# A change to a kernel

A Trainium2 kernel in raw Bass. Each change is traced through the code before it is run; then its result is given, and at the end why.

## The inputs

From the reference program:

~~~python
D_MODEL = 1024
BATCH = 1
SEQ = 256
DEPTH = 1
BRANCH_W = D_MODEL // 2
POOL_WINDOWS = (2, 4, 8, 16)
N_POOL_GROUPS = len(POOL_WINDOWS)
POOL_GROUP_W = BRANCH_W // N_POOL_GROUPS
DILATED_GROUPS = ((128, 1), (512, 4), (2048, 16))
N_ATT_GROUPS = len(DILATED_GROUPS)
HEAD_DIM = 64
HEADS_PER_GROUP = BRANCH_W // HEAD_DIM
N_ATT_HEADS = N_ATT_GROUPS * HEADS_PER_GROUP
QKV_W = N_ATT_HEADS * HEAD_DIM
Q_BLOCK = 128
NUM_BUCKETS = 32
MAX_DISTANCE = 1024
IN_W = 2 * BRANCH_W + 3 * QKV_W + BRANCH_W + 2 * D_MODEL
RMS_EPS = 1e-6
NEG_INF = -1e30
DEPTH_2 = 2
N_MIXERS = 2
N_CONV_LAYERS = (DEPTH_2 + N_MIXERS - 1) // N_MIXERS
N_ATTN_LAYERS = DEPTH_2 // N_MIXERS
CONV_WIDTH = 3
N_HEADS = 16
N_KV_HEADS = 4
HEAD_DIM_2 = D_MODEL // N_HEADS
GROUP = N_HEADS // N_KV_HEADS
WINDOW = 128
BLOCK = 128
NEG_INF_2 = -1e30
N_BUCKETS = 32
MAX_DISTANCE_2 = 128
PEER_HEADS = 8
N_KEYS = 128
N_EXPERTS = N_KEYS * N_KEYS
PEER_TOPK = 16
QUERY_DIM = 256
SUB_DIM = QUERY_DIM // 2
def setup_inputs(seed=0):
    out = dict(first_inputs(seed))
    for name, value in second_inputs(seed + 1).items():
        if name != "x":
            out[name + "_2"] = value
    return out
def setup_inputs(seed=0):
    import zlib
    import numpy as np
    out = dict(_drawn_inputs(seed))
    spreads = {}
    factors = {'b_gate': 8.0,
     'attn_norm_g_2': 8.0,
     'attn_sink_2': 8.0,
     'rel_bias_2': 8.0,
     'ffn_norm_g_2': 8.0,
     'peer_w_q_2': 3.716,
     'peer_subkeys_2': 3.732,
     'peer_u_2': 4.127,
     'peer_v_2': 3.7,
     'final_norm_g_2': 2.873}
    for name, (base, spread) in spreads.items():
        noise = np.random.default_rng([zlib.crc32(name.encode()), seed]).standard_normal(out[name].shape)
        drawn = base * np.exp(spread * noise) if base else spread * noise
        out[name] = __import__('jax').numpy.asarray(drawn.astype(out[name].dtype))
    for name, factor in factors.items():
        out[name] = (out[name] * factor).astype(out[name].dtype)
    return out
~~~

## The kernel

This version passes the check below. Parts that the changes do not touch are left out, as marked.

~~~python
from contextlib import ExitStack
import numpy as np
import concourse.bass as bass
from concourse import mybir
F32 = mybir.dt.float32
U32 = mybir.dt.uint32
ALU = mybir.AluOpType
ACT = mybir.ActivationFunctionType
AX_X = mybir.AxisListType.X
P = 128
SEQ = 256
D = 1024
TILES = SEQ // P
KC = D // P
# ... lines 15 to 17 left out
LOWEST = -3e38
UP = 2.0 ** 26
GUESS = float(0x5f3759df + 2 ** 30)
NEWTON = (3.0, 12.0, 768.0)
# ... lines 22 to 26 left out
HD = 64
# ... lines 28 to 37 left out
PEER_HEADS = 8
# ... lines 39 to 41 left out
UNITS = PEER_HEADS * TILES
GROUP = 2
RING = 8
RING_GROUPS = RING // GROUP
# ... lines 46 to 52 stand in the diff
QUERY_FILLS = (((0, 10), (1, 11), (2, 10)), ((0, 12), (2, 12), (1, 14)))
FREED_BY = {(0, 10): ("queries", 6), (1, 11): ("queries", 7), (2, 10): ("queries", 8),
            (0, 11): ("q2", 3), (2, 11): ("q2", 4), (1, 12): ("kv2", 4)}
KV_FILL, Q_FILLS, OUT_FILL = (1, 12), ((0, 11), (2, 11)), (1, 13)
MIXER_FILLS = (((0, 7), (1, 7)), ((1, 10), (2, 9)))
PARTS = ((0, 0), (0, 0), (1, 0), (2, 0), (3, 0), (0, 1), (1, 1), (2, 1), (3, 1))
NPARTS = len(PARTS)
PART_SLOTS = {2: (1, 2, 4, 5), 3: (15, 18, 19, 20), 4: (27, 29, 31, 33), 5: (42, 44, 46, 48), 6: (52, 54, 56, 58),
              7: (62, 64, 66, 68), 8: (71, 73, 75, 77)}
OUT_SLOTS = (7, 8, 9, 11, 12, 13, 16, 17)
QUERY_AT = {n: (part, m) for part, at_groups in PART_SLOTS.items() for m, n in enumerate(at_groups)}
QUERIES_OUT_AT = {at_groups[-1] + 1: part for part, at_groups in PART_SLOTS.items()}
KEYS_AT = {at_groups[-1] + 2: part for part, at_groups in PART_SLOTS.items()}
SCORES_OUT_AT = {at_groups[-1] + 3: part for part, at_groups in PART_SLOTS.items()}
RESIDUAL_AT, ROOT_AT, SCALED_AT, TURN_AT, TURNED_ACT_AT, TURNED_DVE_AT, CLEAR_AT = 29, 31, 33, 36, 37, 37, 40
TURN2_AT, TURNED2_AT, KV2_AT, KV2_OUT_AT, Q2_AT, Q2_OUT_AT = 83, 85, (86, 87, 89, 90), 92, ((94, 96, 98, 100), (103,)), 101
NORMS = [(0, 0), (0, 1), (1, 0), (2, 0), (1, 1), (2, 1), (3, 0), (3, 1), (4, 0), (4, 1), (5, 0), (5, 1), (6, 0), (6, 1)]
def landed_value(b, use):
    return 16 * sum(FILLS[b][:use + 1])
def done_value(b, use):
    return sum(1 for u in range(use + 1) if (b, u) not in FREED_BY)
def pair_value(layer, n, i=0):
    return layer * (UNITS * UNIT_GROUPS + SINGLES) + n + max(0, n - (UNITS * UNIT_GROUPS - SINGLES)) + i + 1
def step(norm, tile):
    return NORMS.index((norm, tile)) + 1
# ... lines 78 to 91 left out
def constants():
# ... lines 93 to 95 left out
    for g in range(POOL_GROUPS):
        half = 1 << g
        count = np.minimum(pos + half - 1, SEQ - 1) - np.maximum(pos - half, 0) + 1
# ... lines 99 to 101 left out
def build(nc, A, out):
    with ExitStack() as ctx:
        def sb(name, shape, dt=F32):
            return ctx.enter_context(nc.sbuf_tensor(name, shape, dt))
        def sem(name):
            return ctx.enter_context(nc.semaphore(name))
        bias_rows1 = nc.dram_tensor("bias_rows1", [HEADS1, ROWS1], F32)
        bias_rows2 = nc.dram_tensor("bias_rows2", [HEADS2, REL], F32)
        ps = [ctx.enter_context(nc.psum_tensor(f"ps{i}", [P, 1024], F32)) for i in range(4)]
        psA, psB, psC, psD = ps
        wbuf = sb("wbuf", [P, 3, KC, 512])
        x = sb("x", [P, TILES, D])
        xn = sb("xn", [P, TILES, D])
        hT = sb("hT", [P, KC, SEQ])
        gain_row = sb("gain_row", [P, D])
        pf = sb("pf", [P, PF_ALL])
# ... lines 118 to 123 left out
        rinv = sb("rinv", [P, TILES])
# ... lines 125 to 129 left out
        def at(first, *shape):
            n = int(np.prod(shape))
            v = arena[:, first:first + n]
            if len(shape) == 2:
                v = v.rearrange("p (a b) -> p a b", a=shape[0])
            elif len(shape) == 3:
                v = v.rearrange("p (a b c) -> p a b c", a=shape[0], b=shape[1])
            return v
# ... lines 138 to 173 left out
        cT = at(7688, KC, SEQ)
# ... lines 175 to 201 left out
        qT = at(18464, KC, SEQ)
        kT2 = at(20512, 2, SEQ)
        v2 = at(21024, TILES, 256)
        probT2 = at(21536, 2, 4 * P)
        prob2 = at(26368, 3, 2, BIAS2)
        zeros = at(28544, P)
        x_loaded = [sem(f"x_loaded{t}") for t in range(TILES)]
        const_loaded = sem("const_loaded")
        ident_loaded = sem("ident_loaded")
        param_loaded = sem("param_loaded")
        sinks_loaded = sem("sinks_loaded")
        rb_cleared = sem("rb_cleared")
        rb_loaded = sem("rb_loaded")
        pads_zero = sem("pads_zero")
        zeros_ready = sem("zeros_ready")
        rows_done = sem("rows_done")
        rows_copied = sem("rows_copied")
        rows_stored = sem("rows_stored")
        hank0_loaded = sem("hank0_loaded")
        hank4_loaded = sem("hank4_loaded")
# ... lines 222 to 230 left out
        gain_loaded = sem("gain_loaded")
# ... lines 232 to 240 left out
        xn_done = sem("xn_done")
# ... lines 242 to 287 left out
        scores_ready = sem("scores_ready")
# ... lines 289 to 313 left out
        def part_views(layer, part):
# ... lines 315 to 317 left out
            if part < 2 and layer:
                products, keyed = psA[:, 0:512], psA[:, 512:1024]
            else:
                products, keyed = psC[:, buf * 512:(buf + 1) * 512], psD[:, buf * 512:(buf + 1) * 512]
# ... lines 322 to 327 left out
        def _(sp):
# ... lines 329 to 331 left out
            sp.dma_start(pf[:], A["pf"]).then_inc(param_loaded, 16)
            def load_heads(i, b, first):
                sp.wait_ge(chunk_done[b], ONE + i)
                for g in range(NG):
                    at_col = i * P + first + g * 512
                    to = first_landed[g] if i == 0 and b == 0 else w_landed[b]
                    sp.dma_start(wbuf[:, b, :, g * P:(g + 1) * P], w_in[:, :, at_col:at_col + P]).then_inc(to, 16)
# ... lines 339 to 347 left out
            def load(b, use, src):
                if (b, use - 1) in FREED_BY:
                    reader, count = FREED_BY[b, use - 1]
                    sp.wait_ge({"queries": queries_done, "q2": q2_done, "kv2": kv2_done}[reader], count)
                else:
                    sp.wait_ge(chunk_done[b], ONE + done_value(b, use - 1))
                sp.dma_start(wbuf[:, b], src).then_inc(w_landed[b], 16)
# ... lines 355 to 371 left out
            sp.wait_ge(xn_done, step(1, 1))
            sp.dma_start(subk, A["subk"][0].rearrange("p (c n) -> p c n", c=16)).then_inc(subk_loaded, 16)
            sp.dma_start(gain_row[:], A["ffn_norm_g_2"][0].partition_broadcast(P)).then_inc(gain_loaded, 16)
# ... lines 375 to 388 left out
            sp.wait_ge(xn_done, step(3, 1))
            sp.dma_start(gain_row[:], A["ffn_norm_g_2"][1].partition_broadcast(P)).then_inc(gain_loaded, 16)
# ... lines 391 to 400 left out
            sp.wait_ge(xn_done, step(5, 1))
            sp.dma_start(gain_row[:], A["final_norm_g_2"].partition_broadcast(P)).then_inc(gain_loaded, 16)
            sp.wait_ge(xn_done, step(6, 0))
            sp.dma_start(out[0:P], xn[:, 0]).then_inc(out_stored, 16)
            sp.wait_ge(xn_half, 2)
            sp.dma_start(out[P:2 * P, 0:512], xn[:, 1, 0:512]).then_inc(out_stored, 16)
            sp.wait_ge(xn_done, step(6, 1))
            sp.dma_start(out[P:2 * P, 512:D], xn[:, 1, 512:D]).then_inc(out_stored, 16)
            sp.wait_ge(out_stored, 48)
        @block.gpsimd
        def _(pool):
# ... lines 412 to 436 left out
            def gathers(layer):
# ... lines 438 to 442 left out
                for unit in range(UNITS * layer, UNITS * (layer + 1)):
                    pool.wait_ge(expert_ready, unit + layer + (1 if unit == UNITS * layer else 2))
                    for g in range(UNIT_GROUPS):
                        if unit == UNITS * layer and g == UNIT_GROUPS // 2:
                            pool.wait_ge(expert_ready, unit + layer + 2)
                        if unit == UNITS and g == RING_GROUPS - 1:
                            pool.wait_ge(max2_done, 2 * HEADS2)
                        for e in range(g * GROUP, (g + 1) * GROUP):
                            pool.wait_ge(ring_free, unit * TOPK + e + 1)
# ... lines 452 to 461 left out
        def _(act):
            def norm(k, t):
                nc.scalar.activation(xn[:, t], x[:, t], ACT.Square, accum_out=sumsq[:, t:t + 1]).then_inc(sumsq_done, 1)
            def norm_in_halves(layer):
                act.wait_ge(x_half, layer + 1)
                nc.scalar.activation(xn[:, 1, 0:512], x[:, 1, 0:512], ACT.Square, accum_out=small[:, 56:57]).then_inc(sumsq_half, 1)
                act.wait_ge(x_added, (6, 10)[layer])
                nc.scalar.activation(xn[:, 1, 512:D], x[:, 1, 512:D], ACT.Square, accum_out=sumsq[:, 1:2]).then_inc(sumsq_done, 1)
            def turned_out(n, t, gain):
                act.wait_ge(tile_turned, 2 * n + t + 1)
                src, to = tile_columns(n, t), slice(t * P, (t + 1) * P)
                into = hT if n else raw
                if gain is None:
                    last = nc.scalar.activation(into[:, 0:4, to], src[:, 0:4], ACT.Copy)
                else:
                    for c in range(4):
                        last = nc.scalar.activation(into[:, c, to], src[:, c], ACT.Copy, scale=pf[:, gain + c:gain + c + 1])
                last.then_inc(tile_turned_act, 1)
# ... lines 480 to 487 left out
            nc.scalar.activation(row1[0:HEADS1, :], psC[0:HEADS1, 0:ROWS1], ACT.Copy).then_inc(rows_copied, 1)
            nc.scalar.activation(row2[0:HEADS2], psD[0:HEADS2, 0:REL], ACT.Copy).then_inc(rows_copied, 1)
            for i in range(PAIRS1):
                if i:
                    act.wait_ge(chunk_done[0], ONE + i + 1)
                    act.wait_ge(sc1_done, 4 * i)
                    nc.scalar.activation(q1.rearrange("p g (r a) -> p g r a", r=CLASSES),
                                         by_class(psA[:, 0:NG * SEQ].rearrange("p (g t) -> p g t", g=NG)), ACT.Copy,
                                         scale=HD ** -0.5).then_inc(q1_copied, 1)
# ... lines 497 to 510 left out
                halves = psB[:].rearrange("p (t c) -> p t c", t=TILES)
# ... lines 512 to 514 left out
                nc.scalar.activation(v1[upper, :, 2 * P:3 * P], halves[upper, :, P:2 * P], ACT.Copy).then_inc(v1_copied, 1)
            for n, (b, src, dst) in enumerate(((1, psB, sig_a), (2, psC, sig_b))):
                act.wait_ge(chunk_done[b], ONE + 5)
                nc.scalar.activation(dst, src[:], ACT.Sigmoid).then_inc(sig_done, 1)
# ... lines 519 to 527 left out
            for t in range(TILES):
                act.wait_ge(x_added, t + 1)
                norm(1, t)
                act.wait_ge(xn_done, step(1, t))
                norm(2, t)
                turned_out(1, t, PF_CONV)
            for j in range(2):
# ... lines 535 to 537 left out
                nc.scalar.activation(gate_c, (psB, psD)[j][:], ACT.Copy).then_inc(gc_copied, 1)
            def softmax_exp(unit):
                act.wait_ge(topk_done, unit + (ONE + 1))
                nc.scalar.activation(gate_e, sel_v, ACT.Exp, bias=small[:, 8:9], accum_out=small[:, 9:10]).then_inc(gate_exp, 1)
            def queries_out(layer, part):
# ... lines 543 to 546 left out
                    act.wait_ge(keys_done, q - 1)
                nc.scalar.activation(turned, products, ACT.Copy).then_inc(pq_copied, 1)
            def scores_out(layer, part):
# ... lines 550 to 556 stand in the diff
                nc.scalar.activation(kT2[:, :, to], psA[:, 0:2 * P].rearrange("p (c t) -> p c t", c=2), ACT.Copy).then_inc(k2_copied, 1)
            def values_out(t):
                act.wait_ge(kv2_done, 2 * t + 2)
                nc.scalar.activation(v2[:, t], psA[:, 512:768], ACT.Copy).then_inc(v2_copied, 1)
            def peer(layer):
                base = UNITS * layer
                def mix(unit, g):
                    n = (unit - base) * UNIT_GROUPS + g
                    b, e0 = unit % 2, g * GROUP
# ... lines 566 to 568 left out
                    if g == 0:
                        act.wait_ge(gate_ready, unit + 1)
# ... lines 571 to 574 left out
                    act.wait_ge(ring_free, unit * TOPK + e0 + GROUP)
                    for e in range(e0, e0 + GROUP):
                        nc.scalar.activation(diag[:, e % RING], ident, ACT.Copy, scale=coef[:, b, e:e + 1]).then_inc(diag_done, 1)
# ... lines 578 to 582 left out
                def mix_single(unit, e):
# ... lines 584 to 588 left out
                    act.wait_ge(ring_free, unit * TOPK + e + 1)
                    nc.scalar.activation(diag[:, e % RING], gate_diag[:, e - (TOPK - SINGLES * GROUP)], ACT.Copy, scale=act_e[:, b, e:e + 1])\
                        .then_inc(diag_done, 1)
                for n in range(UNITS * UNIT_GROUPS):
# ... lines 593 to 608 left out
                    if n == TURNED_ACT_AT:
                        turned_out((2, 4)[layer], 1, None)
                    if v == PEER_HEADS and g == 5:
                        act.wait_ge(x_added, (5, 9)[layer])
                        norm((4, 6)[layer], 0)
                    if layer == 0 and n == TURNED2_AT:
                        turned_out(3, 0, PF_ATT)
                    if layer == 0 and n == KV2_OUT_AT:
                        keys_out(0)
                        values_out(0)
                norm_in_halves(layer)
# ... lines 620 to 627 stand in the diff
            softmax_exp(0)
            queries_out(0, 2)
            scores_out(0, 2)
            peer(0)
            turned_out(3, 1, PF_ATT)
            keys_out(1)
            def attend(t):
                def copy_probs(n):
# ... lines 636 to 638 left out
                    nc.scalar.activation(probT2[:, n % 2], psD[:, 0:512], ACT.Copy).then_inc(probT2_copied, 1)
                def exp(n, a):
                    at_col = 2 * (n % 4) + a
                    act.wait_ge(max2_done, 2 * n + a + 1)
                    nc.scalar.activation(prob2[:, n % 3, a], prob2[:, n % 3, a], ACT.Exp, scale=-1.0,
                                         bias=small[:, 16 + at_col:17 + at_col],
                                         accum_out=small[:, 24 + at_col:25 + at_col]).then_inc(exp2_done, 1)
                for p in range(8 + 2):
# ... lines 647 to 649 left out
                        values_out(1)
                    if p < 8:
                        exp(8 * t + p, 0)
# ... lines 653 to 660 stand in the diff
            softmax_exp(UNITS)
            attend(1)
            peer(1)
        @block.tensor
        def _(pe):
            mm = nc.tensor.matmul
            def turn(n, t, src, halves=False):
                for c in range(KC):
                    if halves and c == KC // 2:
                        pe.wait_ge(xn_done, step(4, 1))
                    last = nc.tensor.transpose(tile_columns(n, t)[:, c], src[:, t, c * P:(c + 1) * P], ident)
                last.then_inc(tile_turned, 1)
            def turned_in(n, t):
                pe.wait_ge(tile_turned_act, 2 * n + t + 1)
                pe.wait_ge(tile_turned_dve, 2 * n + t + 1)
            def tile_product(dst, b, m, t):
                for k in range(KC):
# ... lines 678 to 691 stand in the diff
                    last.then_inc(mixer_out, 1)
            def columns(dst, b, use, src=hT, k0=0, k1=KC, count=True):
                pe.wait_ge(w_landed[b], landed_value(b, use))
                for m in range(4):
                    for k in range(k0, k1):
                        last = mm(dst[:, m * SEQ:(m + 1) * SEQ], wbuf[:, b, k, m * P:(m + 1) * P], src[:, k - k0],
                                  start=(k == k0), stop=(k == k1 - 1))
                if count:
                    last.then_inc(chunk_done[b], 1)
            pe.wait_ge(ones_ready, 1)
            for _ in range(16):
                mm(psD[:, 0:P], ones, ones, start=True, stop=True)
# ... lines 704 to 716 left out
            def first_queries():
                for g in range(NG):
# ... lines 719 to 722 left out
                    if g == 1:
                        pe.wait_ge(xn_done, step(0, 1))
# ... lines 725 to 761 left out
            def times_v(i, u):
# ... lines 763 to 765 left out
                for kt in range(2):
                    mm(out_of, probT1[:, u, kt], v1[:, kt, a * HD:a * HD + HD], start=(kt == 0), stop=False,
                       skip_group_check=True)
                for r in range(2):
                    last = mm(out_of[r * CLASS:(r + 1) * CLASS], probT1[:, u, 2, r * CLASS:(r + 1) * CLASS],
                              v1[:, t, (1 + r) * P + a * HD:(1 + r) * P + a * HD + HD], start=False, stop=True,
                              skip_group_check=True)
# ... lines 773 to 852 left out
            pe.wait_ge(xn_done, step(2, 0))
# ... lines 854 to 858 left out
            pe.wait_ge(xn_done, step(2, 1))
# ... lines 860 to 881 left out
            def queries(layer, part, m):
# ... lines 883 to 886 left out
                first, count = (2 * part, 2) if part < 2 else (0, 4)
# ... lines 888 to 892 left out
                return last, m == first + count - 1
            def keys(layer, part):
                c, t = PARTS[part]
                q = NPARTS * layer + part
                _, turned, keyed, _ = part_views(layer, part)
                first, count = (2 * part, 2) if part < 2 else (0, 4)
                pe.wait_ge(pq_copied, q + 1)
                if q > 1:
                    pe.wait_ge(scores_ready, q if part == 1 else q - 1)
                elif q:
                    pe.wait_ge(scores_ready, q)
                pe.wait_ge(subk_loaded, 16 * (layer + 1))
                for m in range(count):
                    last = mm(keyed[:, m], turned[:, m], subk[:, 4 * c + first + m], start=True, stop=True)
                last.then_inc(keys_done, 1)
            def clear(t):
                pe.wait_ge(zeros_ready, 1)
                for j in range(2):
                    mm(ps[t][:, j * 512:(j + 1) * 512], zeros, xn[:, 0, 0:512], start=True, stop=False, skip_group_check=True)
            def tile_keys(t, c):
                b = KV_FILL[0]
                last = None
                for k in range(KC):
                    last = mm(psA[:, c * P:(c + 1) * P], wbuf[:, b, k, c * P:(c + 1) * P], hT[:, k, t * P:(t + 1) * P],
# ... lines 917 to 919 left out
            def tile_values(t, first=0, end=KC):
                b = KV_FILL[0]
                for k in range(first, end):
                    last = mm(psA[:, 512:768], hT[:, k, t * P:(t + 1) * P], wbuf[:, b, k, 256:512], start=(k == 0), stop=(k == KC - 1))
                if end == KC:
                    last.then_inc(kv2_done, 1)
            def tile_queries(dst, t, c, j, first=0, end=KC):
                b, use = Q_FILLS[c]
                pe.wait_ge(w_landed[b], landed_value(b, use))
                for k in range(first, end):
                    last = mm(dst[:, j * P:(j + 1) * P], wbuf[:, b, k, j * P:(j + 1) * P], hT[:, k, t * P:(t + 1) * P], start=(k == 0), stop=(k == KC - 1))
                if j == 3 and end == KC:
                    last.then_inc(q2_done, 1)
            def out_step(t, j, p):
# ... lines 934 to 937 left out
                return mm(ps[t][:, j * 512:(j + 1) * 512], hT[:, p, t * P:(t + 1) * P], w[:, p], start=(p == 0), stop=(p == KC - 1),
                          skip_group_check=True)
            def attend(t):
                def scores_of(n):
# ... lines 942 to 944 left out
                    for a in range(2):
                        rows = slice(a * HD, (a + 1) * HD)
                        last = mm(bank2(n, a)[:, 0:SEQ], qT[rows, p, t * P:(t + 1) * P], kT2[rows, p // 4], start=True, stop=True,
                                  skip_group_check=True)
# ... lines 949 to 957 left out
                def times_v(n):
# ... lines 959 to 961 left out
                    for a in range(2):
                        kv = 2 * (n % 8 // 4) + a
                        for kt in range(2):
                            last = mm(psD[a * HD:(a + 1) * HD, 512:512 + P], v2[:, kt, kv * HD:(kv + 1) * HD],
                                      probT2[:, n % 2, (2 * a + kt) * P:(2 * a + kt + 1) * P], start=(kt == 0), stop=(kt == 1),
                                      skip_group_check=True)
# ... lines 968 to 988 left out
            def peer(layer):
                base = UNITS * layer
                def weighted(unit, t, g):
                    n = unit * UNIT_GROUPS + g
                    for e in range(g * GROUP, (g + 1) * GROUP):
                        pe.wait_ge(diag_done, unit * TOPK + e + 1)
                        for s in range(2):
                            last = mm(ps[t][:, s * 512:(s + 1) * 512], diag[:, e % RING],
                                      ring[:, e % RING, D + s * 512:D + (s + 1) * 512],
                                      start=False, stop=False, skip_group_check=True)
                            if n - base * UNIT_GROUPS == UNITS * UNIT_GROUPS - 1 and e == TOPK - 1 and s == 0:
                                last.then_inc(out_half, 1)
                        last.then_inc(ring_free, 1)
                for n in range(UNITS * UNIT_GROUPS):
                    v, g = n // UNIT_GROUPS, n % UNIT_GROUPS
                    weighted(base + v, v // PEER_HEADS, g)
                    if n in QUERY_AT and (layer or QUERY_AT[n][0] > 2):
                        if QUERY_AT[n] == (5, 0):
                            turned_in((2, 4)[layer], 1)
# ... lines 1008 to 1010 left out
                    if layer and n in OUT_SLOTS:
                        j, first = OUT_SLOTS.index(n) // 4, OUT_SLOTS.index(n) % 4 * 2
# ... lines 1013 to 1017 left out
                        out_step(1, j, first)
                        last = out_step(1, j, first + 1)
                        if first == 6:
                            last.then_inc(out2_done if j else chunk_done[OUT_FILL[0]], 1)
                    if n == TURN_AT:
                        pe.wait_ge(x_added, (4, 8)[layer])
                        pe.wait_ge(xn_done, step(3 + 2 * layer, 1))
                        turn((2, 4)[layer], 1, xn)
                    if n == CLEAR_AT:
                        turned_in((2, 4)[layer], 1)
                        clear(1)
                    if layer == 0:
                        if n == TURN2_AT:
                            pe.wait_ge(xn_done, step(4, 0))
                            turn(3, 0, xn)
                        if n == KV2_AT[0]:
                            pe.wait_ge(w_landed[KV_FILL[0]], landed_value(*KV_FILL))
                            turned_in(3, 0)
# ... lines 1036 to 1041 left out
                        for c in range(2):
                            if n in Q2_AT[c]:
                                tile_queries(psC[:, c * 512:(c + 1) * 512], 0, c, Q2_AT[c].index(n))
            def query_part(layer, part, m):
                last, ends = queries(layer, part, m)
                if ends:
# ... lines 1048 to 1061 stand in the diff
            clear(0)
            keys(0, 1)
            for m in range(4):
                query_part(0, 2, m)
            keys(0, 2)
            peer(0)
            for j in (1, 2):
                tile_queries(psC[:, 512:1024], 0, 1, j)
            tile_queries(psC[:, 512:1024], 0, 1, 3, 0, 2)
            pe.wait_ge(xn_half, 1)
            turn(3, 1, xn, halves=True)
            tile_queries(psC[:, 512:1024], 0, 1, 3, 2, KC)
            turned_in(3, 1)
            pe.wait_ge(v2_copied, 1)
            tile_keys(1, 0)
            tile_keys(1, 1)
            pe.wait_ge(edges_zero, 1)
            pe.wait_ge(q2_copied, 2)
# ... lines 1080 to 1095 stand in the diff
            query_part(1, 1, 3)
            keys(1, 1)
            pe.wait_ge(q2_copied, 4)
            attend(1)
            pe.wait_ge(att2_copied, 16)
            pe.wait_ge(scores_ready, NPARTS + 2)
            clear(0)
            peer(1)
        @block.vector
        def _(dve):
            class Chain:
                first, n = 0, 0
                def link(self, ins):
                    self.n += 1
                    ins.then_inc(dve_step, 1)
                    dve.wait_ge(dve_step, self.first + self.n)
                def loop(self, i, per):
                    self.before, self.first, self.n, self.per = self.first + self.n, i * per + (self.first + self.n), 0, per
                def end(self, times):
                    assert self.n == self.per, self.n
                    self.first, self.n = self.before + times * self.per, 0
            chain = Chain()
            link = chain.link
            def root_of(k, t, halves=None):
                m, y, z = meansq[:, t:t + 1], root[:, t:t + 1], rinv[:, t:t + 1]
                if halves is None:
                    dve.wait_ge(sumsq_done, step(k, t))
                    link(nc.vector.tensor_scalar(m, sumsq[:, t:t + 1], -UP / D, -UP * EPS, ALU.mult, ALU.add))
                else:
                    dve.wait_ge(sumsq_half, halves + 1)
                    link(nc.vector.tensor_scalar(small[:, 57:58], small[:, 56:57], -UP / D, -UP * EPS, ALU.mult, ALU.add))
                    dve.wait_ge(sumsq_done, step(k, t))
# ... lines 1128 to 1131 left out
                for n, three in enumerate(NEWTON):
                    to = z if n == len(NEWTON) - 1 else y
                    link(nc.vector.scalar_tensor_tensor(out=z, in0=y, scalar=m, in1=y, op0=ALU.mult, op1=ALU.mult))
                    link(nc.vector.scalar_tensor_tensor(out=to, in0=z, scalar=three, in1=y, op0=ALU.add, op1=ALU.mult))
            def scaled(t, gains, dst, halves=None):
                z = rinv[:, t:t + 1]
                if dst is None:
                    nc.vector.tensor_scalar(row_diag[:, t], ident, z, None, ALU.mult).then_inc(xn_done, 1)
                    return
                if gains is not None:
                    dve.wait_ge(gain_loaded, 16 * gains)
                for part in (slice(0, D),) if halves is None else (slice(0, 512), slice(512, D)):
                    if gains is None:
                        last = nc.vector.tensor_scalar(dst[:, t, part], x[:, t, part], z, None, ALU.mult)
                    else:
                        last = nc.vector.scalar_tensor_tensor(out=dst[:, t, part], in0=x[:, t, part], scalar=z, in1=gain_row[:, part],
                                                              op0=ALU.mult, op1=ALU.mult)
                    if part.stop < D:
                        last.then_inc(xn_half, 1)
                last.then_inc(xn_done, 1)
            def norm(k, t, gains, dst, halves=None):
                root_of(k, t, halves)
                scaled(t, gains, dst, halves)
            def turned_out(n, t, gain):
                dve.wait_ge(tile_turned, 2 * n + t + 1)
                src, to = tile_columns(n, t), slice(t * P, (t + 1) * P)
# ... lines 1158 to 1163 stand in the diff
                last.then_inc(tile_turned_dve, 1)
            def residual(n, t):
                if t == 0:
                    dve.wait_ge(mixer_out, n + 1)
                elif n < 2:
# ... lines 1169 to 1173 left out
                nc.vector.tensor_tensor(x[:, t], ps[t][:], x[:, t], ALU.add).then_inc(x_added, 1)
# ... lines 1175 to 1185 left out
            nc.vector.tensor_tensor(hT[:], raw, root_row.unsqueeze(1).to_broadcast([P, KC, SEQ]), ALU.mult).then_inc(hT_scaled, 1)
# ... lines 1187 to 1207 left out
            def row_max(i, u):
                t, a = u // 2, u % 2
                dve.wait_ge(sc1_done, 4 * i + 2 * t + 2)
                nc.vector.tensor_tensor_reduce(out=bank1(u)[:, 0:ATT1], in0=bank1(u)[:, 0:ATT1], in1=bias1[:, t, 2 * i + a],
                                               scale=-1.0, scalar=-LOWEST, op0=ALU.add, op1=ALU.min,
# ... lines 1213 to 1219 left out
            def output(i, u):
# ... lines 1221 to 1223 left out
                nc.vector.tensor_scalar(att1[:, t, i * P + a * HD:i * P + a * HD + HD], bank1(u)[:, ATT1:ATT1 + HD],
                                        small[:, 10 + u:11 + u], None, ALU.mult).then_inc(att1_done, 1)
# ... lines 1226 to 1234 left out
            for i in range(PAIRS1):
                if i:
                    attended(i - 1, psA)
                for u in range(4):
                    row_max(i, u)
            nc.vector.memset(zeros, 0.0).then_inc(zeros_ready, 1)
            attended(PAIRS1 - 1, psB)
            dve.wait_ge(pads_zero, 1)
            dve.wait_ge(chunk_done[0], ONE + 5)
            link(nc.vector.tensor_copy(uT[:, :, PAD:PAD + SEQ], psA[:].rearrange("p (g t) -> p g t", g=4)))
            def window(dst, src, g, lo, hi, shift):
                left = 1 if shift == 0 else shift
                link(nc.vector.tensor_tensor(dst[:, g:4, PAD + lo:PAD + hi], src[:, g:4, PAD + lo - left:PAD + hi - left],
                                             src[:, g:4, PAD + lo + shift:PAD + hi + shift], ALU.add))
# ... lines 1249 to 1253 left out
            for g in range(4):
                last = nc.vector.tensor_tensor(pooled[:, g], sums[g][:, g, PAD:PAD + SEQ], inv_count[:, g], ALU.mult)
# ... lines 1256 to 1258 left out
            nc.vector.tensor_tensor(gate_a, psB[:], sig_a, ALU.mult).then_inc(gates_done, 1)
            dve.wait_ge(sig_done, 2)
            nc.vector.tensor_tensor(gate_b, psC[:], sig_b, ALU.mult).then_inc(gates_done, 1)
            dve.wait_ge(gates_done, 2)
            dve.wait_ge(att1_turned, 1)
            nc.vector.tensor_tensor(ybT.rearrange("p m (a q) -> p m a q", q=CLASSES),
                                    psD[:].rearrange("p (m q a) -> p m a q", m=4, q=CLASSES),
                                    gate_b.rearrange("p (m a q) -> p m a q", m=4, q=CLASSES), ALU.mult).then_inc(yb_done, 1)
# ... lines 1267 to 1280 left out
            for t in range(TILES):
                residual(0, t)
                norm(1, t, 1, x)
                dve.wait_ge(xn_done, step(1, t))
# ... lines 1285 to 1305 left out
            def peer(layer, attend=None):
# ... lines 1307 to 1334 left out
                def topk_pairs():
                    top16(lambda p, r: sel_v[:, 8 * r:8 * r + 8], lambda p, r: sel_p[:, 8 * r:8 * r + 8], lambda p: cand, 1)
                    nc.vector.tensor_scalar(small[:, 8:9], sel_v[:, 0:1], -1.0, None, ALU.mult).then_inc(topk_done, 1)
# ... lines 1338 to 1358 left out
                def first_largest():
                    nc.vector.tensor_scalar(small[:, 8:9], sel_v[:, 0:1], -1.0, None, ALU.mult).then_inc(topk_done, 1)
# ... lines 1361 to 1367 left out
                def topk_experts(v):
                    unit = base + v
# ... lines 1370 to 1375 left out
                    if v > 1 or layer:
                        dve.wait_ge(ring_free, RING + (unit - 1) * TOPK)
                    nc.vector.tensor_tensor(expert[:, unit % 2], key_ij[:, 0], key_ij[:, 1], ALU.add).then_inc(expert_ready, 1)
                def gates(v):
                    unit = base + v
                    dve.wait_ge(gate_exp, unit + 1)
                    link(nc.vector.reciprocal(small[:, 14:15], small[:, 9:10]))
                    nc.vector.tensor_scalar(gate[:, unit % 2], gate_e, small[:, 14:15], None, ALU.mult).then_inc(gate_ready, 1)
                def dots(v, g):
                    unit = base + v
                    for e in range(g * GROUP, (g + 1) * GROUP):
                        dve.wait_ge(landed[e % RING], 16 * (unit * (TOPK // RING) + e // RING + 1))
                        last = nc.vector.tensor_tensor_reduce(out=ring[:, e % RING, 0:D], in0=xn[:, v // PEER_HEADS],
                                                              in1=ring[:, e % RING, 0:D], scale=1.0, scalar=0.0,
                                                              op0=ALU.mult, op1=ALU.add,
                                                              accum_out=dot[:, unit % 2, e:e + 1])
# ... lines 1392 to 1394 left out
                def tile_out():
                    dve.wait_ge(ring_free, RING + TOPK * (base + PEER_HEADS))
                    nc.vector.tensor_tensor(x[:, 0], psA[:], x[:, 0], ALU.add).then_inc(x_added, 1)
                base = UNITS * layer
                def scores_of(v):
                    head, t = v % PEER_HEADS, v // PEER_HEADS
                    part = head if v < 2 else PARTS.index((head // 2, t))
# ... lines 1402 to 1411 stand in the diff
                if layer:
# ... lines 1413 to 1421 stand in the diff
                for n in range(UNITS * UNIT_GROUPS):
                    v, g = n // UNIT_GROUPS, n % UNIT_GROUPS
# ... lines 1424 to 1462 left out
            def queries2_out(t, c, src):
                dve.wait_ge(q2_done, 2 * t + c + 1)
                rows = src[:, c * 512:(c + 1) * 512].rearrange("p (j t) -> p j t", j=4)
                nc.vector.tensor_scalar(qT[:, 4 * c:4 * c + 4, t * P:(t + 1) * P], rows[:, :, ::-1], HD ** -0.5, None, ALU.mult)\
                    .then_inc(q2_copied, 1)
            def attend(t):
# ... lines 1469 to 1478 left out
                def normalise(n):
                    first = 2 * (n % 4)
# ... lines 1481 to 1486 left out
                def heads_out(n):
                    dve.wait_ge(av2_done, n + 1)
                    nc.vector.tensor_copy(hT[:, n % 8, t * P:(t + 1) * P], psD[:, 512:512 + P][:, ::-1]).then_inc(att2_copied, 1)
# ... lines 1490 to 1512 left out
def kernel(**inputs):
# ... lines 1514 to 1519 left out
    arrays = {n: raw(n) for n in ("x", "w_in", "rel_bias", "w_pool", "w_proj_a", "w_proj_b", "w_out", "final_gain",
                                  "conv_w_in_2", "conv_w_out_2", "attn_sink_2",
                                  "rel_bias_2", "ffn_norm_g_2", "peer_w_q_2", "final_norm_g_2")}
    arrays["peer_uv"] = np.concatenate([raw("peer_u_2"), raw("peer_v_2")], axis=2).reshape(2 * EXPERTS, 2 * D)
    qkv, wo = raw("attn_w_qkv_2")[0], raw("attn_w_o_2")[0]
    by_pairs = qkv[:, :D].reshape(D, 2, 2, 4, HD).transpose(0, 1, 3, 2, 4).reshape(D, D)
    arrays["attn_w_qkv_2"] = np.concatenate([by_pairs, qkv[:, D:]], axis=1)
# ... lines 1527 to 1533 stand in the diff
    aps = {n: nc.dram_tensor(f"in_{n}", a.shape, mybir.dt.from_np(a.dtype), kind="ExternalInput").ap()
           for n, a in arrays.items()}
# ... lines 1536 to 1539 left out
~~~

## The check

Each version is built for the chip and then run in the instruction-level simulator with its race detector on. The run must end, and the outputs must be finite and agree with the reference within bounds. A version can fail by a data race, a semaphore race, a deadlock, NaN or inf, wrong values, a read of memory that it has not written, or a refusal by the build. The simulator fills memory that was never written with NaN and refuses most reads of bytes that still belong to an earlier tile. The race detector takes semaphore waits and drains, with what follows from them, as order. Queue order serves between TensorE's matmuls and transposes, except in the row-tile case below; on another engine it does not order a compute instruction's write after an earlier compute instruction's read, whatever the distance. It also counts as data races, when nothing orders them, two engines on one PSUM bank and 32-partition quadrant, reads included; two matmuls from different row tiles of one tiling mode into one bank and quadrant; and two Pool instructions in which different Q7 cores both read or both write the same 16 partitions, the cores being counted from each operand's start partition. A wait on an engine's compute instruction covers its earlier compute instructions. Most reads of SBUF or PSUM bytes last written under another tensor's name are refused, padding included.

## Change 1, to the kernel above

~~~diff
--- before.py
+++ after.py
@@ -46,7 +46,8 @@
 UNIT_GROUPS = TOPK // GROUP
 SINGLES = 2
 PF_NORM, PF_CONV, PF_ATT, PF_POOL, PF_BG, PF_CW = 0, 8, 16, 24, 28, 44
-PF_ALL = 68
+PF_FFN = 68
+PF_ALL = 84
 C_ID, C_INV, C_IOTA = 0, 128, 1152
 C_ALL = 1168
 FILLS = ([0] + [3] * 3 + [1] * 9, [3] * 4 + [1] * 11, [3] * 4 + [1] + [2] * 2 + [1] * 6)
@@ -550,7 +551,11 @@
                 q = NPARTS * layer + part
                 _, _, keyed, kept = part_views(layer, part)
                 act.wait_ge(keys_done, q + 1)
-                nc.scalar.activation(kept, keyed, ACT.Copy).then_inc(scores_ready, 1)
+                if PARTS[part][1] == 0:
+                    act.wait_ge(xn_done, step(3 + 2 * layer, 0))
+                    nc.scalar.activation(kept, keyed, ACT.Copy, scale=rinv[:, 0:1]).then_inc(scores_ready, 1)
+                else:
+                    nc.scalar.activation(kept, keyed, ACT.Copy).then_inc(scores_ready, 1)
             def keys_out(t):
                 to = slice(t * P, (t + 1) * P)
                 act.wait_ge(kv2_done, 2 * t + 1)
@@ -620,8 +625,8 @@
                 if layer == 0:
                     nc.scalar.activation(small[:, 60:61], ident[:, 0:1], ACT.Exp)
             act.wait_ge(x_added, 3)
+            turned_out(2, 0, PF_FFN)
             norm(3, 0)
-            turned_out(2, 0, None)
             for part in range(2):
                 queries_out(0, part)
                 scores_out(0, part)
@@ -653,8 +658,8 @@
                         exp(8 * t + p, 1)
             attend(0)
             act.wait_ge(x_added, 7)
+            turned_out(4, 0, PF_FFN + KC)
             norm(5, 0)
-            turned_out(4, 0, None)
             for part in range(2):
                 queries_out(1, part)
                 scores_out(1, part)
@@ -678,14 +683,16 @@
                     last = mm(dst[:, m * SEQ + t * P:m * SEQ + (t + 1) * P], wbuf[:, b, k, m * P:(m + 1) * P],
                               hT[:, k, t * P:(t + 1) * P], start=(k == 0), stop=(k == KC - 1))
                 return last
-            def mixer(n, t, j, src, halves=None):
+            def mixer(n, t, j, src, halves=None, first=0, count=KC):
                 b, use = MIXER_FILLS[n][j]
                 pe.wait_ge(w_landed[b], landed_value(b, use))
-                for k in range(KC):
+                for k in range(first, first + count):
                     if halves is not None and k in (0, KC // 2):
                         pe.wait_ge(halves, 1 if k == 0 else 2)
                     last = mm(ps[t][:, j * 512:(j + 1) * 512], src[:, k, t * P:(t + 1) * P], wbuf[:, b, k],
-                              start=(k == 0), stop=(k == KC - 1))
+                              start=(k == 0), stop=(k == KC - 1), skip_group_check=count < KC)
+                if first + count < KC:
+                    return
                 if t == 1:
                     last.then_inc(chunk_done[b], 1)
                 elif j == 1:
@@ -1048,14 +1055,15 @@
                     last.then_inc(queries_done, 1)
             mixer(1, 0, 0, cT, conv_done)
             mixer(1, 0, 1, cT, conv_done)
-            mixer(1, 1, 0, cT)
+            mixer(1, 1, 0, cT, None, 0, 2)
             pe.wait_ge(x_added, 3)
-            pe.wait_ge(xn_done, step(3, 0))
-            turn(2, 0, xn)
+            turn(2, 0, x)
+            mixer(1, 1, 0, cT, None, 2, 1)
             turned_in(2, 0)
             query_part(0, 0, 0)
             query_part(0, 0, 1)
             keys(0, 0)
+            mixer(1, 1, 0, cT, None, 3, 5)
             mixer(1, 1, 1, cT)
             query_part(0, 1, 2)
             query_part(0, 1, 3)
@@ -1080,16 +1088,16 @@
             pe.wait_ge(k2_copied, 2)
             attend(0)
             pe.wait_ge(probT2_copied, 8)
-            for j in range(3):
-                tile_queries(psD[:, 0:512], 1, 0, j)
+            tile_queries(psD[:, 0:512], 1, 0, 0, 0, 5)
             pe.wait_ge(x_added, 7)
-            pe.wait_ge(xn_done, step(5, 0))
-            turn(4, 0, xn)
-            tile_queries(psD[:, 0:512], 1, 0, 3)
+            turn(4, 0, x)
+            tile_queries(psD[:, 0:512], 1, 0, 0, 5, KC)
             turned_in(4, 0)
             query_part(1, 0, 0)
             query_part(1, 0, 1)
             keys(1, 0)
+            for j in range(1, 4):
+                tile_queries(psD[:, 0:512], 1, 0, j)
             for j in range(4):
                 tile_queries(psD[:, 512:1024], 1, 1, j)
             query_part(1, 1, 2)
@@ -1158,6 +1166,9 @@
                 into = hT if n else raw
                 if gain is None:
                     last = nc.vector.tensor_copy(into[:, 4:8, to], src[:, 4:8])
+                elif n in (2, 4):
+                    gains = pf[:, gain + 4:gain + 8].unsqueeze(2).to_broadcast([P, 4, P])
+                    last = nc.vector.tensor_tensor(into[:, 4:8, to], src[:, 4:8], gains, ALU.mult)
                 else:
                     for c in range(4, 8):
                         last = nc.vector.tensor_scalar(into[:, c, to], src[:, c], pf[:, gain + c:gain + c + 1], None, ALU.mult)
@@ -1402,10 +1413,8 @@
                     dve.wait_ge(scores_ready, NPARTS * layer + part + 1)
                     apart()
                 residual(1 + layer, 0)
+                turned_out((2, 4)[layer], 0, PF_FFN + KC * layer)
                 norm(3 + 2 * layer, 0, 2 + layer, xn)
-                turned_out((2, 4)[layer], 0, None)
-                if layer:
-                    queries2_out(1, 0, psD)
                 scores_of(0)
                 topk_keys(0)
                 topk_grid()
@@ -1413,9 +1422,11 @@
                     dve.wait_ge(ring_free, RING + (base - 1) * TOPK)
                 first_experts(0)
                 if layer:
-                    queries2_out(1, 1, psD)
+                    queries2_out(1, 0, psD)
                 first_experts(1)
                 first_largest()
+                if layer:
+                    queries2_out(1, 1, psD)
                 if layer:
                     attend(1)
                 gates(0)
@@ -1527,7 +1538,7 @@
     arrays["attn_w_o_2"] = np.ascontiguousarray(wo.reshape(2, 2, 4, HD, D).transpose(0, 2, 1, 3, 4).reshape(D, D))
     arrays["subk"] = np.ascontiguousarray(raw("peer_subkeys_2").transpose(0, 4, 1, 2, 3).reshape(2, P, 16 * NKEYS))
     arrays["pf"] = np.concatenate([feature_columns(raw(n)) for n in (
-        "norm_gain", "conv_norm_g_2", "attn_norm_g_2", "pool_scale", "b_gate", "conv_w_2")], axis=1)
+        "norm_gain", "conv_norm_g_2", "attn_norm_g_2", "pool_scale", "b_gate", "conv_w_2", "ffn_norm_g_2")], axis=1)
     arrays["const"] = constants()
     arrays["bucket"] = bucket_table()
     nc = bacc.Bacc("TRN2", target_bir_lowering=False, num_devices=1)
~~~

### Trace

Step 1. The diff, hunk by hunk.
- Constants: `PF_FFN = 68`, `PF_ALL = 84`; `pf` grows by 16 columns.
- `scores_out`: tile-0 parts wait on `xn_done` and scale by `rinv[:, 0:1]`.
- ACT, both layers: `turned_out` with a gain moves ahead of `norm(3, 0)` and `norm(5, 0)`.
- `mixer`: gains `first`, `count`, an early return and `skip_group_check`.
- PE layer 0: drops `pe.wait_ge(xn_done, step(3, 0))`, turns `x`, and splits `mixer(1, 1, 0)` as 2+1+5.
- PE layer 1: drops `pe.wait_ge(xn_done, step(5, 0))`, turns `x`, and reorders `tile_queries` in psD.
- DVE `turned_out`: broadcast gain product for n in (2, 4).
- DVE `peer`: `turned_out` before `norm`; `queries2_out` moved later.
- Host: `pf` gets `ffn_norm_g_2`.

Step 2. Do the `pf` columns line up? The offsets are 0, 8, 16, 24, 28, 44, then conv_w with 3*8 = 24 columns reaches 68. ffn_norm_g_2 is 2 layers of 8 columns, so 68..83 and 84 in all. Layer 1 starts at 68 + 8 = 76, which is `PF_FFN + KC * layer`. The growth is 64 bytes per partition, and the total cannot be formed from the printed lines. The body of `feature_columns` is left out; conv_w already passes through it with a leading dimension. `A["ffn_norm_g_2"]` stays in `arrays`.

Step 3. Is the algebra right? Tile 0 of hT now holds x^T * gain. Queries and keys are linear. `keyed[:, m] = mm(..., turned[:, m], subk[...])` puts turned's columns, the tokens, on output partitions, so a per-partition `rinv[:, 0:1]` restores the norm. `PARTS[part][1] == 0` selects parts 0 to 4. Tile 1 still goes through `turned_out(..., 1, None)` from a normalised xn with no extra scale. The values agree.

Step 4. Is `rinv[:, 0:1]` stable while ACT reads it? `step(3, 0)` = index 6 + 1 = 7 and `step(5, 0)` = 11. `root_of` links its writes before `scaled` increments `xn_done`, so the wait covers the write. The last tile-0 part is 4, copied out at n = 33 + 3 = 36. The next write of column 0 is norm 4 on tile 0 (norm 6 in layer 1), after DVE has waited on `scores_ready` for that part in `scores_of`. That orders the reads.

Step 5. Operands of the new product: in0 is PSUM `src[:, 4:8]`, in1 is an SBUF broadcast [P, 4, P], and the output is hT in SBUF. Only one tensor input is in PSUM, which the Trainium skill's PSUM page allows for VectorE. An ACTIVATE takes a [P, 1] scale, as its ScalarE page says. Both are legal.

Step 6. Can the new order deadlock? In layer 0 PE needs `x_added` 3, then ACT and DVE drain the turned tile. DVE goes on to `root_of`, which needs `sumsq_done` from ACT's `norm(3, 0)`; that needs only x and ACT's own `turned_out`. ACT's `scores_out(0, 0)` needs `xn_done` 7. No loop appears. In layer 1 PE `keys(1, 0)` has q = 9 and waits `scores_ready` 8, ACT supplies 10 after `xn_done` 11, and DVE takes `scores_of(0)` before `queries2_out(1, 0, psD)`. PE issues `tile_queries` after `keys(1, 0)` without needing DVE. Nothing cycles.

Step 7. The split mixer. `mixer(1, 1, 0, cT, None, 0, 2)` runs k = 0, 1 with start at k = 0; then k = 2; then 3..7 with stop at 7. The first two calls return before `then_inc`, since 2 < 8 and 3 < 8; the third has 3 + 5 = 8 and increments `chunk_done[b]` once. All write psB[:, 0:512]. Parts 0 and 1 of layer 0 use psC and psD. The definition of `tile_columns` is left out, so its bank for n = 2 is not traced. The increment count is unchanged.

Step 8. What did the dropped `pe.wait_ge(xn_done, step(3, 0))` cover besides the turn? PE reads xn in `clear`: `mm(ps[t][:, j * 512:(j + 1) * 512], zeros, xn[:, 0, 0:512], ...)`. In layer 0 `clear(0)` stands right after `query_part(0, 1, 3)` and before `keys(0, 1)`. The writers of `xn[:, 0]` near it are ACT's Square in `norm(3, 0)` and DVE's `scaled(0, 2, xn)`, whose last instruction raises `xn_done` to 7.

Step 9. PE's waits from just before the turn to `clear(0)`:
- `x_added` 3: DVE's residual, before its norm.
- `turned_in(2, 0)`: `tile_turned_act` 5 and `tile_turned_dve` 5. DVE now does `turned_out` before `norm`, so this stops short of the xn write.
- `keys(0, 0)`: q = 0. It waits `pq_copied` 1, ACT's `queries_out(0, 0)`, which follows `norm(3, 0)` on ACT. That covers the Square, but `queries_out(0, 0)` precedes `scores_out(0, 0)` with its `xn_done` wait. With q = 0 neither branch waits on `scores_ready`. `subk_loaded` 16 follows only `xn_done` step(1, 1).
- The mixers: `w_landed`, fed by loads that wait on `chunk_done`.
- `clear(0)` itself: `zeros_ready` 1, set long before.
Some lines of `queries` are left out. A reuse wait for part 1 could name `pq_copied` at most 1, because `pq_copied` 2 is what its own products lead to.

Step 10. The first wait carrying DVE's xn write to PE is in `keys(0, 1)`: q = 1, `elif q: pe.wait_ge(scores_ready, q)`. It is issued after `clear(0)`. So the DVE write of `xn[:, 0, 0:512]` and PE's two moving reads of the same bytes have no order either way. Multiplication by zeros hides the value, not the access.

Step 11. The same question in layer 1: `clear(0)` there follows `pe.wait_ge(scores_ready, NPARTS + 2)`, and ACT's `scores_out(1, 0)` has waited `xn_done` 11. It is ordered. `clear(1)` at n = 40 follows the n = 36 wait on step(3, 1). Only layer 0's `clear(0)` is exposed.

Step 12. Can x change under the new `turn(2, 0, x)`? The next write of `x[:, 0]` is `tile_out`, which waits on `ring_free` from much later PE matmuls. That access is ordered.

Step 13. Weighing: the arithmetic, counts and progress hold. The fault met first is the unordered pair in layer 0, DVE's `scaled` write of `xn[:, 0]` against the matmuls of `clear(0)`. It depends on missing semaphore order rather than timing, so the race detector should report it. The residual doubt is a wait in the omitted lines.

Verdict before the run: it fails with a data race (chance of passing: 9 in 100).

### Result

The version failed with a data race.

~~~text
RaceCondition: Single-core race (core 0)
READ(xn) without proper synchronization with prior op WRITE(xn) which is DVE instruction #236, but this READ is only synchronized with DVE instructions through #226.
Prior Instruction I-10252 : DVE TensorScalarPtr wait:S[gain_loaded]>=32 out=[dt.float32@xn_set:[[2048, 128], [1, 1024]]] in=[dt.float32@x_set:[[2048, 128], [1, 1024]], dt.float32@rinv_set:[[2, 128], [1, 1]], dt.float32@gain_row_set:[[1024, 128], [1, 1024]]] op0=AluOpType.mult reverse0=False op1=AluOpType.mult reverse1=False apply_transpose=False is_tensor_scalar_addr=False is_scalar_tensor_tensor=True is_tensor_tensor_scan=False negate_second_output=False  update:S[xn_done]++1
Current Instruction I-7057 :  PE Matmult wait:S[zeros_ready]>=1 out=[dt.float32@ps0_set:[[1024, 128], [1, 512]]] in=[dt.float32@xn_set:[[2048, 128], [1, 512]], dt.float32@arena_set+28544:[[30720, 128], [1, 128]]] start_tensor_calc=True stop_tensor_calc=False tile_size=(128, 128) tile_position=(0, 0) 
~~~

## Trying a fix

Step 10 of the trace found this fault. The message's WRITE, DVE #236, is `scaled(0, 2, xn)`, with `gain_loaded` at 32; its READ is the first matmul of layer 0's `clear(0)`, synchronized only through DVE #226. PE needs `xn_done` 7 before that matmul.

~~~diff
--- before.py
+++ after.py
@@ -1068,4 +1068,5 @@
             query_part(0, 1, 2)
             query_part(0, 1, 3)
+            pe.wait_ge(xn_done, step(3, 0))
             clear(0)
             keys(0, 1)
~~~

The wait orders both matmuls of `clear(0)` behind DVE's last write of `xn[:, 0]`, and leaves the early `turn(2, 0, x)` alone. DVE reaches `xn_done` 7 from the turned tile and ACT's `norm(3, 0)`, both fed by work PE issued earlier, so no loop forms. No count or space changes. Later accesses of `xn` are ordered as before. The main risk is a second fault in the reordered layer 1, where some lines are left out. Chance of passing: 80 in 100.

The patched version passed the check.

The run confirms that `xn_done` 7 before `clear(0)` removes the race and that nothing else fails the check; it was not run on a chip. The patch cures the fault and gives up only the overlap of two clearing matmuls with DVE's norm, since `keys(0, 1)` next waits for `pq_copied` 2, which ACT raises after its own wait on `xn_done` 7. The forecast's "DVE's last write of `xn[:, 0]`" is false: it is the last before `clear(0)`; norm 4 on tile 0 writes it later.

## Why change 1 failed

The check's rule decides: a write and a read on two engines need a semaphore path. Before the change, `pe.wait_ge(xn_done, step(3, 0))` stood ahead of `turn(2, 0, xn)` in PE's queue and so protected the later `clear(0)` too.

By the code's arithmetic a chip would likely be unharmed (not run): old or new `xn` bytes are finite, and `zeros` makes every product zero.

The trace in hindsight. The forecast before the first run was right, by the right cause. Steps 8 to 10 decided it: they found the second user of the dropped wait, listed PE's remaining waits, and placed the first covering one after `clear(0)`.

Recounted: `step(3, 0)` is 7, `step(5, 0)` is 11, `turned_in(2, 0)` waits for 5, and `pf` grows by 64 bytes. Step 11's step(3, 1) is layer 0's value; layer 1 waits on step(5, 1).

Step 10 names the wrong wait as the first to carry the write to PE. `keys(0, 1)` waits for `pq_copied` 2 before `scores_ready` 1, and ACT's `queries_out(0, 1)` comes after `scores_out(0, 0)` with its wait on `xn_done` 7. Both waits come after `clear(0)`, so the race stands.

Steps 7 and 9 leaned on left-out lines, `tile_columns` and part of `queries`. The message settles the doubt of step 9. The patched version keeps the scaling, the split mixer and the reordered queries and passes, which bears out steps 2 to 7 in the simulator.

To carry over. When a change drops a wait because its nearest reader now uses another buffer, follow that engine's queue onward for every later access to the old buffer. Include operands whose value does not matter, such as the moving side of a multiplication by zeros.
